# Two-layer block: neighbourhood and dilated attention, gated convolution, split-precision matmuls

A Trainium2 kernel in raw Bass, and a series of changes to it. Each change is traced through the code, then its result is given.

For each of two layers the kernel streams 40 weight chunks through two `raw` slots, and ScalarE and Pool split each chunk into `w_hi` and `w_lo` for the matmuls, except that VectorE makes the very first `w_lo`. Nine input tiles are computed first. A loop of 43 slots then runs 40 attention units, in which PE scores, VectorE takes maxima, ScalarE exponentiates and Pool normalises, while the remaining tiles, the convolution taps and the layer norm are interleaved. The `misc` bank is shared by twelve uses per layer, serialised by `misc_ready` and `misc_free`. Every engine runs its own program, ordered against the others only by counting semaphores whose targets are computed from the layer, slot and chunk numbers.

## The inputs

The reference program's inputs, by name, type and shape:

~~~text
x: float32 [1, 512, 1024]
norm_g: float32 [2, 1024]
w_in: float32 [2, 1024, 3712]
na_rpb: float32 [2, 4, 15, 31]
conv_w: float32 [2, 31, 384]
conv_b: float32 [2, 384]
conv_ln_g: float32 [2, 384]
conv_ln_b: float32 [2, 384]
pw_w: float32 [2, 384, 384]
pw_b: float32 [2, 384]
w_out: float32 [2, 1024, 1024]
final_g: float32 [1024]
~~~

## The kernel

This version passes the check below. Parts that the changes do not touch are left out, as marked.

~~~python
from contextlib import ExitStack
import numpy as np
import concourse.bass as bass
from concourse import mybir
F32 = mybir.dt.float32
F32R = mybir.dt.float32r
ALU = mybir.AluOpType
ACT = mybir.ActivationFunctionType
P = 128
SEQ = 512
D = 1024
DEPTH = 2
GRID_W = 64
ROWS = SEQ // GRID_W
HD = 64
NA_HEADS, DIL_HEADS = 4, 6
WIN_COLS = 16
PATTERNS = ((128, 1), (512, 4), (2048, 16))
CONV_CH = 384
TAPS = 31
HALO = TAPS // 2
EPS = 1e-6
NEG = -1e30
KD = D // P
CT = CONV_CH // P
QT = SEQ // P
IN_TILES = [("cb", 0), ("bq", 0), ("ca", 0), ("bk", 0), ("cb", 1), ("ca", 1), ("bq", 1), ("cb", 2), ("bk", 1),
# ... lines 28 to 32 left out
PART_AT = {"aq": 0, "ak": 256, "av": 512, "ag": 768, "bq": 1024, "bk": 1408, "bv": 1792, "bg": 2176,
           "ca": 2560, "cb": 2944, "cg": 3328}
N_IN = len(IN_TILES)
PRE = 9
N_CH = N_IN + CT + KD
RAW = 2
SPL = 4
AHEAD = SPL - 1
LOAD_AHEAD = AHEAD + RAW
assert N_CH % RAW == 0 and N_CH % SPL == 0
PAIRS = 5
DPAIRS = DIL_HEADS // 2
UPP = 8
UNITS = PAIRS * UPP
LAG = 2
PROBS = LAG + 2
SLOTS = UNITS + LAG + 1
DUNITS = DPAIRS * UPP
Y_OF_PAIR = [2, 3, 4, 0, 1]
K_ORDER = [2, 3, 4, 0, 5, 6, 1, 7]
NAW = 32
NA_LO = [0, 8, 24, 32]
NKEY = ROWS * NAW
NEG_TILE = 896
PREP = 8 + CT * TAPS + 4 * CT
P_G, P_W, P_B = 0, 8, 8 + CT * TAPS
P_LG, P_LB, P_PB = P_B + CT, P_B + 2 * CT, P_B + 3 * CT
X_BEFORE_W1 = 4
LN_SUM, LN_MEAN, LN_COL, LN_BC, LN_SILU = 23, 24, 27, 29, 31
X_LATE = 6
PRE_TAPS, SLOT_TAPS = 5, 3
def unit(n):
    return n // UPP, n % 2, (n % UPP) // 2
def build(nc, xT, w_in, w_pw, w_out, prm, gfin, nabias, lncnt, rope, out):
    with ExitStack() as ctx:
        def sb(name, shape, dt=F32):
            return ctx.enter_context(nc.sbuf_tensor(name, shape, dt))
        def bank(name):
            return ctx.enter_context(nc.psum_tensor(name, [P, SEQ], F32))
        def sem(name):
            return ctx.enter_context(nc.semaphore(name))
# ... lines 74 to 131 left out
        yhi_ready = sem("yhi_ready")
        ylo_ready = sem("ylo_ready")
        tile_done = sem("tile_done")
        act_used = sem("act_used")
        acc_free = sem("acc_free")
        sq_ready = sem("sq_ready")
        add_done = sem("add_done")
        misc_ready = sem("misc_ready")
        misc_free = sem("misc_free")
        pow_ready = sem("pow_ready")
        diag_ready = sem("diag_ready")
        cbt_ready = sem("cbt_ready")
        u_ready = sem("u_ready")
# ... lines 145 to 171 left out
        MISC_COL, MISC_BC = 0, 1
        MISC_V = {0: [2], 1: [3], 2: [4], 3: [6, 8], 4: [10, 11]}
        MISC_MEAN, MISC_LCOL, MISC_LBC = 5, 7, 9
        MISC_L = 12
        V_AT = {5: (0, 0), 13: (1, 0), 17: (2, 0), 25: (3, 0), 28: (3, 1), 34: (4, 0), 36: (4, 1)}
        ROPES = 2 * DPAIRS
        ADD_L = (KD - 1) + 2 * (CT - 1)
        LN_ADDS = KD - 1 + CT - 1
        SQ_L = KD + CT
        STEPS = CT * (TAPS + 1)
        ACC0 = N_CH + 2
        def chunk_src(l, c):
            if c < N_IN:
                return w_in[l, c], KD
            if c < N_IN + CT:
                return w_pw[l, c - N_IN], CT
            return w_out[l, c - N_IN - CT], KD
        def rows_of(c):
            return CT if N_IN <= c < N_IN + CT else KD
        def follows(l, c):
            l, c = (l, c) if c < N_CH else (l + 1, c - N_CH)
            return (l, c) if l < DEPTH else None
        def gate_at(c):
            return 2 * (c - PRE) + 2
        TH_SEQ = [key for _, _, key in sorted(
            [(LN_SILU + j, 0, ("ln", j)) for j in range(CT)] +
            [(gate_at(c), 1, t) for c, t in enumerate(IN_TILES) if t[0][1] == "g"])]
        TH_L = len(TH_SEQ)
        Y_OF_GATE = {"ag": 0, "bg": 2, "cg": 5}
        def emptied(l, c):
            return ACC0 + N_CH * l + c + 1
        def x_tile(l, k):
            return emptied(l - 1, N_IN + CT + k)
        def bank_of(c):
            return sc[0] if c == 2 else acc[c % 2]
        def v_tile(g):
            return IN_TILES.index(("bv", g) if g < DPAIRS else ("av", g - DPAIRS))
        def rope_of(c):
            kind, j = IN_TILES[c]
            return 2 * j + (kind == "bk") if kind in ("bq", "bk") else None
        def qk_of(c):
            kind, j = IN_TILES[c]
            return (j + (kind[0] == "a") * DPAIRS, kind[1] == "k") if kind[1] in "qk" else None
        HI_AT = {2 * (IN_TILES.index(t) - PRE) + (4 if t[0][0] == "b" else 2): qk_of(IN_TILES.index(t))
                 for t in IN_TILES if t[0][1] in "qk"}
        def tile_at(n):
            return PRE + n // 2, n % 2 == 1
        FINAL = [(sc[0], 0, 0), (sc[1], 1, 0), (tp[0], 2, 0), (tp[1], 3, 0),
# ... lines 220 to 223 left out
        def _(sp):
            def load(l, c, wait):
                src, k = chunk_src(l, c)
                if wait:
                    sp.wait_ge(lo_ready, N_CH * l + c - RAW + 1)
                sp.dma_start(raw[:, c % RAW, 0:k, :], src).then_inc(raw_in[c % RAW], 16)
            def load_next(l, c):
                if (f := follows(l, c + LOAD_AHEAD)) is not None:
                    load(*f, True)
            def swap(l, r):
                sp.wait_ge(acc_free, emptied(l, IN_TILES.index(("bk" if r % 2 else "bq", r // 2))))
                for h in range(4):
                    o = 32 * (h ^ 1)
                    sp.dma_start(zsw[32 * h:32 * h + 32, :], zs[o:o + 32, :]).then_inc(swap_in, 16)
            def load_bias(l, un):
                b = un - DUNITS
                sp.wait_ge(m_ready, UNITS * l + (un - 1 if b >= 2 else DUNITS - 4))
                sp.dma_start(bias[:, b % 2, :], nabias[l, b]).then_inc(bias_in[b % 2], 16)
            sp.dma_start(par[:, :], prm[0]).then_inc(par_in, 16)
            load(0, 0, False)
            for i, k in enumerate(K_ORDER):
                sp.dma_start(x[:, k, :], xT[:, k, :]).then_inc(x_in[k], 16)
                if i == X_BEFORE_W1 - 1:
                    load(0, 1, False)
            for c in range(2, RAW):
                load(0, c, False)
            sp.dma_start(cs[:, :, :], rope).then_inc(const_in, 16)
            sp.dma_start(cnt[:, :], lncnt).then_inc(const_in, 16)
            sp.dma_start(gf[:, :], gfin).then_inc(const_in, 16)
            for c in range(RAW, LOAD_AHEAD):
                load(0, c, True)
            for l in range(DEPTH):
                for c in range(PRE):
                    load_next(l, c)
                    if (r := rope_of(c)) is not None:
                        swap(l, r)
                for n in range(UNITS):
                    c, ends = tile_at(n)
                    if not ends:
                        load_next(l, c)
                    elif (r := rope_of(c)) is not None:
                        swap(l, r)
                    if n == DUNITS - 4:
# ... lines 267 to 280 left out
        def _(pe):
            def products(c, a_hi, a_lo, first=0, end=None, order=None, ready=None, used=None):
                slot, to, K = c % SPL, bank_of(c), rows_of(c)
                end = K if end is None else end
                for i in range(first, end):
                    k = i if order is None else order[i]
                    if ready is not None:
                        pe.wait_ge(ready[0], ready[1] + i + 1)
                    nc.tensor.matmul(to[:, :], w_hi[:, slot, k, :], a_hi[:, k, :], start=i == 0, stop=False)
                    nc.tensor.matmul(to[:, :], w_lo[:, slot, k, :], a_hi[:, k, :], start=False, stop=False)
# ... lines 291 to 295 left out
            def open_tile(l, c):
                pe.wait_ge(lo_ready, N_CH * l + c + 1)
                if c == 2:
                    if l:
                        pe.wait_ge(m_ready, UNITS * l)
                else:
                    pe.wait_ge(acc_free, emptied(l, c - 2))
            def in_tile(l, c, first=0, end=KD, ready=None):
                if first == 0:
                    open_tile(l, c)
                products(c, act_hi, act_lo, first, end, order=K_ORDER, ready=ready)
            def take_misc(l, k):
                pe.wait_ge(misc_free, MISC_L * l + k)
            def norm_col(l, k, adds):
                take_misc(l, k)
                pe.wait_ge(add_done, adds)
                for a in range(QT):
                    last = nc.tensor.matmul(misc[:, a * P:(a + 1) * P], ssq[:, a * P:(a + 1) * P], ones[:, :],
                                            start=True, stop=True)
                last.then_inc(misc_ready, 1)
            def norm_bc(l, k, diags):
                take_misc(l, k)
                pe.wait_ge(diag_ready, diags)
                nc.tensor.matmul(misc[:, :], ones[:, :], acc2[:, :],
                                 start=True, stop=True).then_inc(misc_ready, 1)
            def scores(l, n):
                g, h, b = unit(n)
                if n % UPP == 0:
                    pe.wait_ge(q_lo, PAIRS * l + g + 1)
                    pe.wait_ge(klo_own, PAIRS * l + g + 1)
                    pe.wait_ge(klo_other, PAIRS * l + g + 1)
                if n >= 2:
                    pe.wait_ge(m_ready, UNITS * l + n - 1)
                q = qs[:, g % 2, h, b * P:(b + 1) * P]
                first, w = (0, SEQ) if g < DPAIRS else (ROWS * NA_LO[b], NKEY)
                for i, k in enumerate((k_hi, k_lo)):
# ... lines 332 to 334 left out
            def turn(l, n):
                g, h, b = unit(n)
                pe.wait_ge(p_ready, UNITS * l + n + 1)
                if n >= 2:
                    pe.wait_ge(pt_ready, UNITS * l + n - 1)
                blocks = QT if g < DPAIRS else NKEY // P
                for k in range(blocks):
                    last = nc.tensor.transpose(tp[n % 2][:, k * P:(k + 1) * P],
                                               prob[:, n % PROBS, k * P:(k + 1) * P], ident[:, :])
                last.then_inc(t_ready, 1)
            def turn_v(l, g, rnd):
                pe.wait_ge(acc_free, emptied(l, v_tile(g)))
                take_misc(l, MISC_V[g][rnd])
                for i in range(QT):
# ... lines 349 to 356 left out
            def values(l, g):
                pe.wait_ge(pt_ready, UNITS * l + UPP * (g + 1))
                pe.wait_ge(misc_free, MISC_L * l + MISC_V[g][-1] + 1)
                if g >= 1:
                    pe.wait_ge(pair_final, PAIRS * l + g)
                if g < DPAIRS:
                    for k in range(QT):
# ... lines 364 to 375 left out
            def ln_mean(l):
                take_misc(l, MISC_MEAN)
                pe.wait_ge(add_done, ADD_L * l + LN_ADDS)
                nc.tensor.matmul(misc[:, :], mean_w[:, :], ssq[:, :], start=True, stop=True).then_inc(misc_ready, 1)
            pe.wait_ge(consts, 5)
            for l in range(DEPTH):
                in_tile(l, 0, ready=(xlo_ready, KD * l))
# ... lines 383 to 388 left out
                for n in range(SLOTS):
# ... lines 390 to 392 left out
                    else:
                        c = N_IN + n - UNITS
                        open_tile(l, c)
                        pe.wait_ge(slo_ready, CT * (l + 1))
                        products(c, s_hi, s_lo)
                    if n >= UPP + LAG and n % UPP == LAG and n < UNITS + LAG:
# ... lines 399 to 431 left out
        def _(act):
            def split_hi(l, c):
                K = rows_of(c)
                if N_CH * l + c >= SPL:
                    act.wait_ge(tile_done, N_CH * l + c - SPL + 1)
                act.wait_ge(raw_in[c % RAW], 16 * (N_CH // RAW * l + c // RAW + 1))
                nc.scalar.activation(w_hi[:, c % SPL, 0:K, :], raw[:, c % RAW, 0:K, :], ACT.Copy).then_inc(hi_ready, 1)
            def split_next(l, c):
                if (f := follows(l, c + AHEAD)) is not None:
                    split_hi(*f)
            def x_there(l, k):
                if l == 0:
                    act.wait_ge(x_in[k], 16)
                else:
                    act.wait_ge(acc_free, x_tile(l, k))
            def squares(l, i, k):
                x_there(l, k)
                if i >= 2:
                    act.wait_ge(add_done, ADD_L * l + max(1, i - 2))
                nc.scalar.activation(sq[:, i % 2, :], x[:, k, :], ACT.Square).then_inc(sq_ready, 1)
            def ln_squares(l, j):
                act.wait_ge(misc_free, MISC_L * l + MISC_MEAN + 1)
                if j >= 2:
                    act.wait_ge(add_done, ADD_L * l + LN_ADDS + 1)
                nc.scalar.activation(sq[:, j % 2, :], y[:, KD - CT + j, :], ACT.Square).then_inc(sq_ready, 1)
            def x_hi(l, i):
                k = K_ORDER[i]
                x_there(l, k)
                if l:
                    if i < KD - 1:
                        act.wait_ge(act_used, (KD - 1) * (l - 1) + i + 1)
                    else:
                        act.wait_ge(tile_done, N_CH * l)
                nc.scalar.activation(act_hi[:, k, :], x[:, k, :], ACT.Copy,
                                     scale=par[:, P_G + k:P_G + k + 1]).then_inc(xhi_ready, 1)
            def tanh(l, key, src):
                i = TH_SEQ.index(key)
                act.wait_ge(th_used, TH_L * l + i)
                nc.scalar.activation(th[:, :], src, ACT.Tanh).then_inc(th_ready, 1)
            def exps(l, n):
                w = SEQ if n < DUNITS else NKEY
                act.wait_ge(m_ready, UNITS * l + n + 1)
                nc.scalar.activation(prob[:, n % PROBS, 0:w], prob[:, n % PROBS, 0:w], ACT.Exp, scale=-1.0,
                                     bias=nmx[:, n % 4:n % 4 + 1],
                                     accum_out=den[:, n % 4:n % 4 + 1]).then_inc(e_ready, 1)
            def qk_split(l, g, is_k):
                if g < DPAIRS:
                    act.wait_ge(zc_ready, ROPES * l + 2 * g + is_k + 1)
                else:
                    act.wait_ge(acc_free, emptied(l, IN_TILES.index(("ak" if is_k else "aq", g - DPAIRS))))
                for h in range(2):
                    own = slice(HD * h, HD * (h + 1))
                    for o in (own, slice(HD * (1 - h), HD * (2 - h)))[:1 + is_k]:
                        last = nc.scalar.activation((k_hi if is_k else qs)[o, g % 2, h, :], zc[own, :], ACT.Copy)
                last.then_inc(qk_hi, 1)
            def empty_turn(l, n):
                g, h, b = unit(n)
                act.wait_ge(t_ready, UNITS * l + n + 1)
                if n % UPP == 0 and g:
                    act.wait_ge(pv_done, PAIRS * l + g)
                kk = QT if g < DPAIRS else NKEY // P
                nc.scalar.activation(pT[:, h, 0:kk, b * P:(b + 1) * P],
                                     tp[n % 2][:, 0:kk * P].rearrange("p (k t) -> p k t", t=P),
                                     ACT.Copy).then_inc(pt_ready, 1)
            def y_hi(l, i):
                k = K_ORDER[i]
                if i == 0:
                    act.wait_ge(tile_done, N_CH * l + N_IN)
                if k >= KD - CT:
                    act.wait_ge(acc_free, emptied(l, N_IN + k - (KD - CT)))
                else:
                    act.wait_ge(pair_final, PAIRS * l + Y_OF_PAIR.index(k) + 1)
                nc.scalar.activation(act_hi[:, k, :], y[:, k, :], ACT.Copy).then_inc(yhi_ready, 1)
            def v_out(l, g, rnd):
                if g >= 2:
                    act.wait_ge(pv_done, PAIRS * l + g - 1)
                act.wait_ge(misc_ready, MISC_L * l + MISC_V[g][rnd] + 1)
                nc.scalar.activation(v[:, g % 2, rnd * QT:(rnd + 1) * QT, :],
                                     misc[:, :].rearrange("p (k t) -> p k t", t=P), ACT.Copy).then_inc(misc_free, 1)
            def with_final_gain(k):
                if k == 0:
                    act.wait_ge(ylo_ready, KD * DEPTH)
                    act.wait_ge(const_in, 48)
                nc.scalar.activation(y[:, k, :], x[:, k, :], ACT.Copy, scale=gf[:, k:k + 1]).then_inc(xg_ready, 1)
            split_hi(0, 0)
            for l in range(DEPTH):
# ... lines 518 to 542 left out
                for n in range(SLOTS):
# ... lines 544 to 552 left out
                        qk_split(l, *HI_AT[n])
                    if n - 1 in V_AT:
                        v_out(l, *V_AT[n - 1])
                    if n == LN_MEAN + 1:
                        for j in range(CT):
                            ln_squares(l, j)
                    if 0 < n - LN_SILU <= CT:
                        j = n - LN_SILU - 1
                        act.wait_ge(th_used, TH_L * l + TH_SEQ.index(("ln", j)) + 1)
                        nc.scalar.activation(s_hi[:, j, :], y[:, KD - CT + j, :], ACT.Copy).then_inc(shi_ready, 1)
                    if 0 <= n - LN_SILU < CT:
                        j = n - LN_SILU
                        act.wait_ge(hn_ready, CT * (l + 1))
                        tanh(l, ("ln", j), y[:, KD - CT + j, :])
                    if n and n % 2 == 0 and n <= UNITS:
                        c = tile_at(n - 1)[0]
                        kind, j = IN_TILES[c]
                        if kind in Y_OF_GATE:
# ... lines 571 to 585 left out
            for i in range(0, len(FINAL), 2):
                to, a, _ = FINAL[i]
                act.wait_ge(fin_ready, i + 1)
                nc.scalar.activation(res[:, i, :], to[:, :], ACT.Copy, scale=rcol[:, a:a + 1]).then_inc(res_act, 1)
        @block.gpsimd
        def _(pool):
            def split_lo(l, c):
                K = rows_of(c)
                pool.wait_ge(hi_ready, N_CH * l + c + 1)
                nc.gpsimd.tensor_tensor(w_lo[:, c % SPL, 0:K, :], raw[:, c % RAW, 0:K, :],
                                        w_hi[:, c % SPL, 0:K, :], ALU.subtract).then_inc(lo_ready, 1)
            def split_next(l, c):
                if (f := follows(l, c + AHEAD)) is not None:
                    split_lo(*f)
            def add_squares(l, k, base=0):
                sqs, adds = (SQ_L * l, ADD_L * l) if base == 0 else (SQ_L * l + KD, ADD_L * l + LN_ADDS)
                pool.wait_ge(sq_ready, sqs + k + 1)
                if k >= 2:
                    pool.wait_ge(add_done, adds + k - 1)
                a = sq[:, 0, :] if k == 1 else ssq[:, :]
                nc.gpsimd.tensor_tensor(ssq[:, :], a, sq[:, k % 2, :], ALU.add).then_inc(add_done, 1)
            def root(l, k):
                pool.wait_ge(misc_free, MISC_L * l + k + 1)
                nc.gpsimd.tensor_tensor(rcol[:, :], col[:, :], nhalf[:, :], ALU.pow).then_inc(pow_ready, 1)
            def norm(l, n):
                w = SEQ if n < DUNITS else NKEY
                pool.wait_ge(r_ready, UNITS * l + n + 1)
                nc.gpsimd.tensor_scalar(prob[:, n % PROBS, 0:w], prob[:, n % PROBS, 0:w], rden[:, n % 4:n % 4 + 1],
                                        1.0, ALU.mult, ALU.mult).then_inc(p_ready, 1)
            def rotate(l, r):
                pool.wait_ge(swap_in, 64 * (ROPES * l + r + 1))
                nc.gpsimd.tensor_tensor(zsw, zsw, cs[:, 1, :], ALU.mult).then_inc(t2_ready, 1)
            def k_split_lo(l, g):
                pool.wait_ge(qk_hi, 2 * (PAIRS * l + g + 1))
                nc.gpsimd.tensor_tensor(k_lo[0:HD, g % 2, 0, :], zc[0:HD, :], k_hi[0:HD, g % 2, 0, :],
                                        ALU.subtract).then_inc(klo_own, 1)
            nc.gpsimd.memset(ident[:, :], 0.0).then_inc(consts, 1)
            nc.gpsimd.memset(ones[:, :], 1.0).then_inc(consts, 1)
            nc.gpsimd.memset(mean_w[:, :], 1.0 / CONV_CH).then_inc(consts, 1)
            nc.gpsimd.memset(nhalf[:, :], -0.5).then_inc(consts, 1)
            pool.wait_ge(consts, 4)
            nc.gpsimd.affine_select(out=ident[:, :], in_=ident[:, :], compare_op=ALU.not_equal, fill=1.0, base=0,
                                    pattern=[[-1, P]], channel_multiplier=1).then_inc(consts, 1)
            pool.wait_ge(lo_ready, 1)
            split_lo(0, 1)
            for l in range(DEPTH):
                if l == 0:
                    split_lo(0, 2)
                    pool.wait_ge(const_in, 48)
                else:
                    add_squares(l, KD - 1)
                root(l, MISC_COL)
                for c in range(PRE):
                    split_next(l, c)
                    if c < PRE - 1 and (r := rope_of(c)) is not None:
                        rotate(l, r)
                    if (gk := HI_AT.get(2 * (c - PRE) + 2)) is not None and gk[1]:
                        k_split_lo(l, gk[0])
                for n in range(UNITS + 1):
                    if n:
                        norm(l, n - 1)
                    if n < UNITS and n % 2 == 0:
                        split_next(l, tile_at(n)[0])
                    if n % 2 and (r := rope_of(tile_at(n - 2)[0])) is not None:
                        rotate(l, r)
                    if (gk := HI_AT.get(n - 1)) is not None and gk[1]:
                        k_split_lo(l, gk[0])
                    if n == LN_SUM:
                        pool.wait_ge(conv_step, STEPS * (l + 1))
                        for j in range(1, CT):
                            a = y[:, KD - CT, :] if j == 1 else ssq[:, :]
                            nc.gpsimd.tensor_tensor(ssq[:, :], a, y[:, KD - CT + j, :], ALU.add).then_inc(add_done, 1)
                            pool.wait_ge(add_done, ADD_L * l + KD - 1 + j)
                    if n == LN_MEAN + 1:
                        for j in range(1, CT):
                            add_squares(l, j, base=1)
                    if n == LN_BC - 1:
                        root(l, MISC_LCOL)
                for c in range(N_IN, N_CH):
                    split_next(l, c)
                    if c >= N_IN + CT + 2:
                        add_squares(l + 1, c - (N_IN + CT) - 1)
            root(DEPTH, MISC_COL)
        @block.vector
        def _(dve):
            own = [0]
            def step(ins):
                own[0] += 1
                ins.then_inc(dve_own, 1)
                dve.wait_ge(dve_own, own[0])
            def column(l, k, width):
                dve.wait_ge(misc_ready, MISC_L * l + k + 1)
                nc.vector.tensor_scalar(col[:, :], misc[:, :].rearrange("p (a t) -> p a t", a=QT)[:, :, 0], 1.0 / width, EPS, ALU.mult, ALU.add)\
                    .then_inc(misc_free, 1)
            def diagonals(i):
                dve.wait_ge(pow_ready, i + 1)
                for a in range(QT):
                    last = nc.vector.tensor_scalar(diag[:, a, :], ident[:, :], rcol[:, a:a + 1], None, ALU.mult)
                last.then_inc(diag_ready, 1)
            def take_factor(l):
                dve.wait_ge(misc_ready, MISC_L * l + MISC_BC + 1)
                nc.vector.tensor_copy(rstd[:, :], misc[:, :]).then_inc(misc_free, 1)
                dve.wait_ge(misc_free, MISC_L * l + MISC_BC + 1)
            def scaled(dst, c, factor):
                return nc.vector.scalar_tensor_tensor(out=dst, in0=bank_of(c)[:, :], scalar=factor, in1=rstd[:, :],
                                                      op0=ALU.mult, op1=ALU.mult)
            def scaled_by_column(dst, c, factor):
                def view(a):
                    return a.rearrange("p (r c) -> p r c", c=GRID_W)
                return nc.vector.scalar_tensor_tensor(out=dst.rearrange("p (c r) -> p r c", c=GRID_W),
                                                      in0=view(bank_of(c)[:, :]), scalar=factor, in1=view(rstd[:, :]),
                                                      op0=ALU.mult, op1=ALU.mult)
            def empty_tile(l, c):
                kind, j = IN_TILES[c]
                dve.wait_ge(tile_done, N_CH * l + c + 1)
                if kind == "cb":
                    scaled(u[:, j, HALO:HALO + SEQ], c, 0.5).then_inc(acc_free, 1)
                elif kind == "ca":
                    half = y[:, KD - CT + j, :]
                    scaled(half, c, 0.5).then_inc(acc_free, 1)
                    dve.wait_ge(acc_free, emptied(l, c))
                    dve.wait_ge(cbt_ready, CT * l + j + 1)
                    mid = u[:, j, HALO:HALO + SEQ]
                    nc.vector.scalar_tensor_tensor(out=mid, in0=mid, scalar=1.0, in1=half, op0=ALU.add,
                                                   op1=ALU.mult).then_inc(u_ready, 1)
                elif kind in ("bq", "bk"):
                    scaled(zs, c, HD ** -0.5 if kind == "bq" else 1.0).then_inc(acc_free, 1)
                    dve.wait_ge(acc_free, emptied(l, c))
                    if kind == "bq" and PAIRS * l + j:
                        dve.wait_ge(klo_own, PAIRS * l + j)
                    if kind == "bk":
                        dve.wait_ge(q_lo, PAIRS * l + j + 1)
                    nc.vector.tensor_tensor(zc[:, :], zs, cs[:, 0, :], ALU.mult).then_inc(dve_own, 1)
                    own[0] += 1
                elif kind in ("bv", "av"):
                    g = j if kind == "bv" else DPAIRS + j
                    if g:
                        dve.wait_ge(misc_free, MISC_L * l + MISC_V[g - 1][-1] + 1)
                    (scaled if kind == "bv" else scaled_by_column)(vT[:, :], c, 1.0).then_inc(acc_free, 1)
                elif kind == "aq":
                    def by_block(a):
                        return a.rearrange("p (r b c) -> p r b c", b=QT, r=ROWS)
                    dve.wait_ge(klo_own, PAIRS * l + DPAIRS + j)
                    ins = nc.vector.tensor_tensor(zc[:, :].rearrange("p (b r c) -> p r b c", b=QT, r=ROWS),
                                                  by_block(bank_of(c)[:, :]), by_block(rstd[:, :]), ALU.mult)
                    ins.then_inc(acc_free, 1)
                elif kind == "ak":
                    dve.wait_ge(q_lo, PAIRS * l + DPAIRS + j + 1)
                    scaled_by_column(zc[:, :], c, HD ** -0.5).then_inc(acc_free, 1)
                else:
                    scaled(y[:, Y_OF_GATE[kind] + j, :], c, 0.5).then_inc(acc_free, 1)
            def rotated(l, r):
                g = r // 2
                dve.wait_ge(t2_ready, ROPES * l + r + 1)
                dve.wait_ge(dve_own, own[0])
                nc.vector.tensor_tensor(zc[:, :], zc[:, :], zsw, ALU.add).then_inc(zc_ready, 1)
            def split_lo(l, g, is_k):
                dve.wait_ge(qk_hi, 2 * (PAIRS * l + g) + is_k + 1)
                lo, hi = (k_lo, k_hi) if is_k else (qs, qs)
                for h, to in ((0, 1), (1, 0), (1, 1))[:2 + is_k]:
                    own, o = HD * h, HD * to
                    last = nc.vector.tensor_tensor(lo[o:o + HD, g % 2, h, :], zc[own:own + HD, :],
                                                   hi[own:own + HD, g % 2, h, :], ALU.subtract)
                last.then_inc(klo_other if is_k else q_lo, 1)
            def conv_taps(l, first, count):
                for i in range(first, min(first + count, STEPS)):
                    j, t = divmod(i, TAPS + 1)
                    dst = (y[:, KD - CT + j, :], acc2[:, :])[t % 2]
                    if t == 0:
                        dve.wait_ge(u_ready, CT * l + j + 1)
                    if STEPS * l + i:
                        dve.wait_ge(conv_step, STEPS * l + (i if t == TAPS or t < 2 else i - 1))
                    src = u[:, j, t % TAPS:t % TAPS + SEQ]
                    w = par[:, P_W + TAPS * j + t % TAPS:P_W + TAPS * j + t % TAPS + 1]
                    if t == 0:
                        ins = nc.vector.tensor_scalar(dst, src, w, par[:, P_B + j:P_B + j + 1], ALU.mult, ALU.add)
                    elif t == 1:
                        ins = nc.vector.tensor_scalar(dst, src, w, None, ALU.mult)
                    elif t < TAPS:
                        ins = nc.vector.scalar_tensor_tensor(out=dst, in0=src, scalar=w, in1=dst, op0=ALU.mult,
                                                             op1=ALU.add)
                    else:
                        a = y[:, KD - CT + j, :]
                        ins = nc.vector.tensor_tensor(a, a, acc2[:, :], ALU.add)
                    ins.then_inc(conv_step, 1)
            def maxima(l, n):
                g, h, b = unit(n)
                dve.wait_ge(s_ready, UNITS * l + n + 1)
                if n >= PROBS:
                    dve.wait_ge(t_ready, UNITS * l + n - PROBS + 1)
                if g < DPAIRS:
                    w, add = SEQ, cnt[:, P * (QT - 1 - b):P * (QT - 1 - b) + SEQ]
                else:
                    w, i = NKEY, n - DUNITS
                    dve.wait_ge(bias_in[i % 2], 16 * (UPP * l + i // 2 + 1))
                    add = bias[:, i % 2, :]
                nc.vector.tensor_tensor_reduce(out=prob[:, n % PROBS, 0:w], in0=sc[n % 2][:, 0:w], in1=add, scale=-1.0,
                                               scalar=3e38, op0=ALU.add, op1=ALU.min,
                                               accum_out=nmx[:, n % 4:n % 4 + 1]).then_inc(m_ready, 1)
            def reciprocal(l, n):
                dve.wait_ge(e_ready, UNITS * l + n + 1)
                nc.vector.reciprocal(rden[:, n % 4:n % 4 + 1], den[:, n % 4:n % 4 + 1]).then_inc(r_ready, 1)
            def silu(l, key, t):
                dve.wait_ge(th_ready, TH_L * l + TH_SEQ.index(key) + 1)
                nc.vector.scalar_tensor_tensor(out=t, in0=th[:, :], scalar=1.0, in1=t, op0=ALU.add,
                                               op1=ALU.mult).then_inc(th_used, 1)
            def gated(l, g):
                dve.wait_ge(pv_done, PAIRS * l + g + 1)
                gate = ("bg", g) if g < DPAIRS else ("ag", g - DPAIRS)
                dve.wait_ge(th_used, TH_L * l + TH_SEQ.index(gate) + 1)
                t = y[:, Y_OF_PAIR[g], :]
                if g < DPAIRS:
                    ins = nc.vector.tensor_tensor(t, ob[:, :], t, ALU.mult)
                else:
                    t = t.rearrange("p (r b c) -> p r b c", b=QT, r=ROWS)
                    o = ob[:, :].rearrange("p (b r c) -> p r b c", b=QT, r=ROWS)
                    ins = nc.vector.tensor_tensor(t, o, t, ALU.mult)
                ins.then_inc(pair_final, 1)
            def pointwise(l, j):
                dve.wait_ge(tile_done, N_CH * l + N_IN + j + 1)
                dve.wait_ge(th_used, TH_L * l + TH_SEQ.index(("cg", j)) + 1)
                t = y[:, KD - CT + j, :]
                nc.vector.scalar_tensor_tensor(out=t, in0=acc[(N_IN + j) % 2][:, :],
                                               scalar=par[:, P_PB + j:P_PB + j + 1], in1=t, op0=ALU.add,
                                               op1=ALU.mult).then_inc(acc_free, 1)
            def y_lo(l, i):
                k = K_ORDER[i]
                dve.wait_ge(yhi_ready, KD * l + i + 1)
                nc.vector.tensor_tensor(act_lo[:, k, :], y[:, k, :], act_hi[:, k, :], ALU.subtract)\
                    .then_inc(ylo_ready, 1)
            def add_product(l, k):
                c = N_IN + CT + k
                dve.wait_ge(tile_done, N_CH * l + c + 1)
                nc.vector.tensor_tensor(x[:, k, :], x[:, k, :], bank_of(c)[:, :], ALU.add).then_inc(acc_free, 1)
            def add_squares(l, i):
                dve.wait_ge(sq_ready, SQ_L * l + i + 1)
                if i >= 2:
                    dve.wait_ge(add_done, ADD_L * l + i - 1)
                nc.vector.tensor_tensor(ssq[:, :], sq[:, 0, :] if i == 1 else ssq[:, :], sq[:, i % 2, :],
                                        ALU.add).then_inc(add_done, 1)
            def x_lo(l, i):
                k = K_ORDER[i]
                dve.wait_ge(xhi_ready, KD * l + i + 1)
                nc.vector.scalar_tensor_tensor(out=act_lo[:, k, :], in0=x[:, k, :],
                                               scalar=par[:, P_G + k:P_G + k + 1], in1=act_hi[:, k, :],
                                               op0=ALU.mult, op1=ALU.subtract).then_inc(xlo_ready, 1)
            nc.vector.memset(u[:, :, :], 0.0).then_inc(cleared, 1)
            dve.wait_ge(cleared, 1)
            nc.vector.memset(nmx[:, :], 0.0).then_inc(acc_free, ACC0)
            for l in range(DEPTH):
                dve.wait_ge(par_in, 16 * (l + 1))
                step(nc.vector.tensor_scalar(parh[:, :], par[:, P_LG:P_LG + 2 * CT], 0.5, None, ALU.mult))
                if l == 0:
                    dve.wait_ge(hi_ready, 1)
                    nc.vector.tensor_tensor(w_lo[:, 0, :, :], raw[:, 0, :, :], w_hi[:, 0, :, :],
                                            ALU.subtract).then_inc(lo_ready, 1)
                for i in range(KD):
                    if l and i == X_LATE:
# ... lines 844 to 855 left out
                take_factor(l)
                taps = 0
                for c in range(PRE):
                    if (gk := HI_AT.get(2 * (c - PRE))) is not None:
                        split_lo(l, *gk)
                    empty_tile(l, c)
                    if c > IN_TILES.index(("ca", 0)) - 1:
                        conv_taps(l, taps, PRE_TAPS)
                        taps += PRE_TAPS
                    if c and (r := rope_of(c - 1)) is not None:
                        rotated(l, r)
                for n in range(SLOTS):
                    if n < UNITS:
                        maxima(l, n)
                    if 0 < n <= UNITS:
                        reciprocal(l, n - 1)
                    if n > UPP + LAG and n % UPP == LAG + 1 and n < SLOTS - 1:
                        gated(l, n // UPP - 1)
                    if n and n % 2 == 1:
                        c = tile_at(n - 2)[0] if 2 <= n <= UNITS + 1 else 0
                        if n >= 2 and IN_TILES[c][0] in Y_OF_GATE:
                            kind, j = IN_TILES[c]
                            silu(l, (kind, j), y[:, Y_OF_GATE[kind] + j, :])
                    if n and n % 2 == 0 and n <= UNITS:
                        if (r := rope_of(tile_at(n - 4)[0])) is not None:
                            rotated(l, r)
                        empty_tile(l, tile_at(n - 1)[0])
                    if (gk := HI_AT.get(n - 1)) is not None:
                        split_lo(l, *gk)
                    count = SLOT_TAPS - (n % 4 == 0)
                    conv_taps(l, taps, count)
                    taps += count
                    if n == LN_MEAN:
                        dve.wait_ge(misc_ready, MISC_L * l + MISC_MEAN + 1)
                        for j in range(CT):
                            t = y[:, KD - CT + j, :]
                            last = nc.vector.tensor_tensor(t, t, misc[:, :], ALU.subtract)
                        last.then_inc(misc_free, 1)
                    if n == LN_COL:
                        column(l, MISC_LCOL, CONV_CH)
                    if n == LN_BC - 1:
                        diagonals(2 * l + 1)
                    if n == LN_BC:
                        dve.wait_ge(misc_ready, MISC_L * l + MISC_LBC + 1)
                        for j in range(CT):
                            t = y[:, KD - CT + j, :]
                            last = nc.vector.tensor_tensor(t, t, misc[:, :], ALU.mult)
                        last.then_inc(misc_free, 1)
                        dve.wait_ge(misc_free, MISC_L * l + MISC_LBC + 1)
                        for j in range(CT):
                            t = y[:, KD - CT + j, :]
                            nc.vector.tensor_scalar(t, t, parh[:, j:j + 1], parh[:, CT + j:CT + j + 1], ALU.mult,
                                                    ALU.add).then_inc(hn_ready, 1)
                    if 0 <= n - LN_SILU < CT:
                        j = n - LN_SILU
                        silu(l, ("ln", j), y[:, KD - CT + j, :])
                    if 0 < n - LN_SILU <= CT:
                        j = n - LN_SILU - 1
                        dve.wait_ge(shi_ready, CT * l + j + 1)
                        nc.vector.tensor_tensor(s_lo[:, j, :], y[:, KD - CT + j, :], s_hi[:, j, :], ALU.subtract)\
                            .then_inc(slo_ready, 1)
                    if n > UNITS:
                        pointwise(l, n - UNITS - 1)
                        y_lo(l, n - UNITS - 1)
                pointwise(l, CT - 1)
                gated(l, PAIRS - 1)
                for i in range(CT - 1, KD):
# ... lines 923 to 932 left out
            for i in range(1, len(FINAL), 2):
                to, a, _ = FINAL[i]
                dve.wait_ge(fin_ready, i + 1)
                nc.vector.tensor_scalar(res[:, i, :], to[:, :], rcol[:, a:a + 1], None, ALU.mult).then_inc(res_dve, 1)
def by_partition(a):
    *lead, r, c = a.shape
    a = a.reshape(*lead, r // P, P, c // P, P)
    n = len(lead)
    return a.transpose(*range(n), n + 2, n + 1, n, n + 3)
def dil_table():
    diff = np.arange(NEG_TILE)[None, :] - P * (QT - 1) - np.arange(P)[:, None]
    count = np.zeros(diff.shape, np.int64)
    for w, d in PATTERNS:
        count += (np.abs(diff) <= (w // 2) // d * d) & (diff % d == 0)
    return np.where(count > 0, np.log(np.maximum(count, 1)), NEG).astype(np.float32)
def rope_table():
    half = HD // 2
    ang = np.arange(SEQ)[None, :] * 10000.0 ** (-np.arange(half) * 2.0 / HD)[:, None]
    cos, sin = np.cos(ang), np.sin(ang)
    out = np.stack([np.tile(cos, (4, 1)), np.concatenate([-sin, sin, -sin, sin])], 1)
    return np.ascontiguousarray(out.astype(np.float32))
def na_bias(rpb):
# ... lines 955 to 965 left out
    L = rpb.shape[0]
    full = full.reshape(L, NA_HEADS // 2, 2, QT, P, NKEY).transpose(0, 1, 3, 2, 4, 5)
    return np.ascontiguousarray(full.reshape(L, 2 * UPP, P, NKEY))
def kernel(x, norm_g, w_in, na_rpb, conv_w, conv_b, conv_ln_g, conv_ln_b, pw_w, pw_b, w_out, final_g):
# ... lines 970 to 973 left out
    def tiles(a):
        return a.reshape(DEPTH, -1, P).transpose(0, 2, 1)
# ... lines 976 to 990 left out
    aps = [nc.dram_tensor(k, a.shape, mybir.dt.from_np(a.dtype), kind="ExternalInput").ap() for k, a in arrays.items()]
    aps.append(nc.dram_tensor("out", (QT, P, D), F32, kind="ExternalOutput").ap())
# ... lines 993 to 996 left out
~~~

## The check

Each version is built for the chip and then run in the instruction-level simulator with its race detector on. The run must end, and the outputs must be finite and agree with the reference within bounds. A version can fail by a data race (a PSUM bank conflict among them), a semaphore race, a deadlock, NaN or inf, wrong values, a read of memory that it has not written, or a refusal by the build. The simulator fills memory that was never written with NaN and refuses most reads of bytes that still belong to an earlier tile.

## Change 1, to the kernel above

~~~diff
--- before.py
+++ after.py
@@ -58,9 +58,10 @@
 P_G, P_W, P_B = 0, 8, 8 + CT * TAPS
 P_LG, P_LB, P_PB = P_B + CT, P_B + 2 * CT, P_B + 3 * CT
 X_BEFORE_W1 = 4
-LN_SUM, LN_MEAN, LN_COL, LN_BC, LN_SILU = 23, 24, 27, 29, 31
+LN_SUM, LN_MEAN, LN_COL, LN_BC, LN_SILU = 23, 24, 27, 30, 31
 X_LATE = 6
-PRE_TAPS, SLOT_TAPS = 5, 3
+TAPS_BEFORE = 2
+PRE_TAPS, SLOT_TAPS = 4, 3
 def unit(n):
     return n // UPP, n % 2, (n % UPP) // 2
 def build(nc, xT, w_in, w_pw, w_out, prm, gfin, nabias, lncnt, rope, out):
@@ -135,6 +136,7 @@
         act_used = sem("act_used")
         acc_free = sem("acc_free")
         sq_ready = sem("sq_ready")
+        pool_sq = sem("pool_sq")
         add_done = sem("add_done")
         misc_ready = sem("misc_ready")
         misc_free = sem("misc_free")
@@ -194,7 +196,7 @@
         def gate_at(c):
             return 2 * (c - PRE) + 2
         TH_SEQ = [key for _, _, key in sorted(
-            [(LN_SILU + j, 0, ("ln", j)) for j in range(CT)] +
+            [(LN_SILU + 2 * j, 0, ("ln", j)) for j in range(CT)] +
             [(gate_at(c), 1, t) for c, t in enumerate(IN_TILES) if t[0][1] == "g"])]
         TH_L = len(TH_SEQ)
         Y_OF_GATE = {"ag": 0, "bg": 2, "cg": 5}
@@ -245,8 +247,7 @@
                 sp.dma_start(x[:, k, :], xT[:, k, :]).then_inc(x_in[k], 16)
                 if i == X_BEFORE_W1 - 1:
                     load(0, 1, False)
-            for c in range(2, RAW):
-                load(0, c, False)
+            load(0, RAW, True)
             sp.dma_start(cs[:, :, :], rope).then_inc(const_in, 16)
             sp.dma_start(cnt[:, :], lncnt).then_inc(const_in, 16)
             sp.dma_start(gf[:, :], gfin).then_inc(const_in, 16)
@@ -254,9 +255,9 @@
                 load(0, c, True)
             for l in range(DEPTH):
                 for c in range(PRE):
-                    load_next(l, c)
                     if (r := rope_of(c)) is not None:
                         swap(l, r)
+                    load_next(l, c)
                 for n in range(UNITS):
                     c, ends = tile_at(n)
                     if not ends:
@@ -556,12 +557,13 @@
                     if n == LN_MEAN + 1:
                         for j in range(CT):
                             ln_squares(l, j)
-                    if 0 < n - LN_SILU <= CT:
-                        j = n - LN_SILU - 1
+                    j, phase = divmod(n - LN_SILU, 2)
+                    if phase == 0 and 0 < j <= CT:
+                        j -= 1
                         act.wait_ge(th_used, TH_L * l + TH_SEQ.index(("ln", j)) + 1)
                         nc.scalar.activation(s_hi[:, j, :], y[:, KD - CT + j, :], ACT.Copy).then_inc(shi_ready, 1)
-                    if 0 <= n - LN_SILU < CT:
-                        j = n - LN_SILU
+                    j, phase = divmod(n - LN_SILU, 2)
+                    if phase == 0 and 0 <= j < CT:
                         act.wait_ge(hn_ready, CT * (l + 1))
                         tanh(l, ("ln", j), y[:, KD - CT + j, :])
                     if n and n % 2 == 0 and n <= UNITS:
@@ -659,7 +661,7 @@
                     if n == LN_MEAN + 1:
                         for j in range(1, CT):
                             add_squares(l, j, base=1)
-                    if n == LN_BC - 1:
+                    if n == LN_BC - 2:
                         root(l, MISC_LCOL)
                 for c in range(N_IN, N_CH):
                     split_next(l, c)
@@ -859,11 +861,12 @@
                     if (gk := HI_AT.get(2 * (c - PRE))) is not None:
                         split_lo(l, *gk)
                     empty_tile(l, c)
-                    if c > IN_TILES.index(("ca", 0)) - 1:
-                        conv_taps(l, taps, PRE_TAPS)
-                        taps += PRE_TAPS
-                    if c and (r := rope_of(c - 1)) is not None:
-                        rotated(l, r)
+                    for i in range(PRE_TAPS):
+                        if i == TAPS_BEFORE and c and (r := rope_of(c - 1)) is not None:
+                            rotated(l, r)
+                        if c >= IN_TILES.index(("ca", 0)):
+                            conv_taps(l, taps, 1)
+                            taps += 1
                 for n in range(SLOTS):
                     if n < UNITS:
                         maxima(l, n)
@@ -871,6 +874,13 @@
                         reciprocal(l, n - 1)
                     if n > UPP + LAG and n % UPP == LAG + 1 and n < SLOTS - 1:
                         gated(l, n // UPP - 1)
+                    j, phase = divmod(n - LN_SILU, 2)
+                    if phase == 1 and 0 < j <= CT:
+                        dve.wait_ge(shi_ready, CT * l + j)
+                        nc.vector.tensor_tensor(s_lo[:, j - 1, :], y[:, KD - CT + j - 1, :], s_hi[:, j - 1, :],
+                                                ALU.subtract).then_inc(slo_ready, 1)
+                    if phase == 1 and 0 <= j < CT:
+                        silu(l, ("ln", j), y[:, KD - CT + j, :])
                     if n and n % 2 == 1:
                         c = tile_at(n - 2)[0] if 2 <= n <= UNITS + 1 else 0
                         if n >= 2 and IN_TILES[c][0] in Y_OF_GATE:
@@ -882,7 +892,7 @@
                         empty_tile(l, tile_at(n - 1)[0])
                     if (gk := HI_AT.get(n - 1)) is not None:
                         split_lo(l, *gk)
-                    count = SLOT_TAPS - (n % 4 == 0)
+                    count = SLOT_TAPS
                     conv_taps(l, taps, count)
                     taps += count
                     if n == LN_MEAN:
@@ -906,14 +916,6 @@
                             t = y[:, KD - CT + j, :]
                             nc.vector.tensor_scalar(t, t, parh[:, j:j + 1], parh[:, CT + j:CT + j + 1], ALU.mult,
                                                     ALU.add).then_inc(hn_ready, 1)
-                    if 0 <= n - LN_SILU < CT:
-                        j = n - LN_SILU
-                        silu(l, ("ln", j), y[:, KD - CT + j, :])
-                    if 0 < n - LN_SILU <= CT:
-                        j = n - LN_SILU - 1
-                        dve.wait_ge(shi_ready, CT * l + j + 1)
-                        nc.vector.tensor_tensor(s_lo[:, j, :], y[:, KD - CT + j, :], s_hi[:, j, :], ALU.subtract)\
-                            .then_inc(slo_ready, 1)
                     if n > UNITS:
                         pointwise(l, n - UNITS - 1)
                         y_lo(l, n - UNITS - 1)
~~~

The change spaces the layer-norm SiLU steps two slots apart, moves `LN_BC` and `rotated` while `root` stays in slot 28, evens out the convolution taps, puts `swap` before `load_next` in the first nine tiles, and issues `load(0, RAW, True)` ahead of the constants. Two things are to be checked: whether every chunk is loaded into `raw` exactly once as `raw_in` counts it, and whether the `tanh` and `silu` calls follow `TH_SEQ`.

`RAW` is 2, so the deleted `for c in range(2, RAW)` issued nothing. `LOAD_AHEAD` is 3 + 2 = 5, and the kept `for c in range(RAW, LOAD_AHEAD):` already loads chunks 2, 3 and 4. SP now issues chunk 2 twice, with the three constant loads between. Both copies write slot 0 of `raw`, add 16 to `raw_in[0]`, and wait only for `lo_ready` at 2 − 2 + 1 = 1, which shows that chunk 0 was consumed and nothing more.

The Trainium skill's DMA page says that writes of two DMAs on one queue are not ordered; only the full completion count orders them. SP does not wait for the first copy before it issues the second, so the two writes of `raw` are unordered. The surplus 16 would also satisfy `split_hi(0, 4)`, which awaits 48, without chunk 4, but that load stands behind both copies.

`TH_SEQ` holds: the `ln` keys 31, 33 and 35 match the `tanh` slots, their `silu` calls fall in 32, 34 and 36, and gate `silu` calls in odd slots. The double write of `raw` decides.

Verdict: it fails with a data race.

Result: the version failed with a data race.

~~~text
RaceCondition: Single-core race (core 0)
WRITE(raw) without proper synchronization with prior op WRITE(raw) that updates raw_in0 to 32, but this WRITE only waited on raw_in0 >= 16. Both are SDMA packets (numbered per (queue, engine) ring, over the whole run, in the order their producers registered them): prior is packets on HWDGE queue of SP (qSPDynamicHW) engines 0,1,2,3,4,5,6,7,8,9,10,11,12,13,14,15 (#11 on engine 0); current is packets on HWDGE queue of SP (qSPDynamicHW) engines 0,1,2,3,4,5,6,7,8,9,10,11,12,13,14,15 (#15 on engine 0): same ring (engine 0), but no packet from #11 up to (not including) #15 carries DMB or WB, and a b [cut]
[cut]
~~~

## Change 2, to the kernel above

This one passes the check and is taken as given; a later change starts from it.

~~~diff
--- before.py
+++ after.py
@@ -882,7 +882,7 @@
                         empty_tile(l, tile_at(n - 1)[0])
                     if (gk := HI_AT.get(n - 1)) is not None:
                         split_lo(l, *gk)
-                    count = SLOT_TAPS - (n % 4 == 0)
+                    count = SLOT_TAPS
                     conv_taps(l, taps, count)
                     taps += count
                     if n == LN_MEAN:
~~~

## Change 3, to the kernel above

~~~diff
--- before.py
+++ after.py
@@ -659,7 +659,7 @@
                     if n == LN_MEAN + 1:
                         for j in range(1, CT):
                             add_squares(l, j, base=1)
-                    if n == LN_BC - 1:
+                    if n == LN_BC - 2:
                         root(l, MISC_LCOL)
                 for c in range(N_IN, N_CH):
                     split_next(l, c)
~~~

The change has the Pool engine issue the layer-norm `root` one slot earlier, in the slot numbered `LN_COL`. Two things are to be checked: whether the `misc_free` count that `root` awaits can be reached without any `norm` that Pool issues after it, and whether `rcol` is rewritten only after its earlier readers finish and before `diagonals(2 * l + 1)` reads it.

`root` awaits `misc_free` at 12·l + 8, raised by `column(l, MISC_LCOL, CONV_CH)`, which VectorE issues at the end of slot 27. `root` now stands after `norm(l, 26)` and ahead of `norm(l, 27)` and slot 28's `split_next`. `norm(l, 26)` needs `reciprocal(l, 26)`, issued in VectorE slot 27 before `column`. `norm(l, 27)` needs `reciprocal(l, 27)`, issued in slot 28 behind `column` on a strict FIFO queue. Everything Pool issues from `norm(l, 27)` on therefore already followed `column` in the kernel above, so `column` needs none of it and the count is reachable.

The wait itself is unchanged. `take_misc` makes the uses of `misc` serial, so the count includes use `MISC_BC`, released by `take_factor`. `norm_bc` fills that use after `diag_ready`, which the last `rcol` reader in `diagonals` raises. `column` carries the increment, so `col` is complete too.

`diagonals(2 * l + 1)`, in slot 28, awaits `pow_ready` at 2·l + 2. Two roots per layer raise it, so only the moved `root` reaches that count before `rcol` is read.

Verdict: it passes the check.

Result: the version passed the check.

## Change 4, on top of change 2

~~~diff
--- before.py
+++ after.py
@@ -58,9 +58,10 @@
 P_G, P_W, P_B = 0, 8, 8 + CT * TAPS
 P_LG, P_LB, P_PB = P_B + CT, P_B + 2 * CT, P_B + 3 * CT
 X_BEFORE_W1 = 4
-LN_SUM, LN_MEAN, LN_COL, LN_BC, LN_SILU = 23, 24, 27, 29, 31
+LN_SUM, LN_MEAN, LN_COL, LN_BC, LN_SILU = 23, 24, 27, 30, 31
 X_LATE = 6
-PRE_TAPS, SLOT_TAPS = 5, 3
+TAPS_BEFORE = 2
+PRE_TAPS, SLOT_TAPS = 4, 3
 def unit(n):
     return n // UPP, n % 2, (n % UPP) // 2
 def build(nc, xT, w_in, w_pw, w_out, prm, gfin, nabias, lncnt, rope, out):
@@ -194,7 +195,7 @@
         def gate_at(c):
             return 2 * (c - PRE) + 2
         TH_SEQ = [key for _, _, key in sorted(
-            [(LN_SILU + j, 0, ("ln", j)) for j in range(CT)] +
+            [(LN_SILU + 2 * j, 0, ("ln", j)) for j in range(CT)] +
             [(gate_at(c), 1, t) for c, t in enumerate(IN_TILES) if t[0][1] == "g"])]
         TH_L = len(TH_SEQ)
         Y_OF_GATE = {"ag": 0, "bg": 2, "cg": 5}
@@ -254,9 +255,9 @@
                 load(0, c, True)
             for l in range(DEPTH):
                 for c in range(PRE):
-                    load_next(l, c)
                     if (r := rope_of(c)) is not None:
                         swap(l, r)
+                    load_next(l, c)
                 for n in range(UNITS):
                     c, ends = tile_at(n)
                     if not ends:
@@ -556,12 +557,13 @@
                     if n == LN_MEAN + 1:
                         for j in range(CT):
                             ln_squares(l, j)
-                    if 0 < n - LN_SILU <= CT:
-                        j = n - LN_SILU - 1
+                    j, phase = divmod(n - LN_SILU, 2)
+                    if phase == 0 and 0 < j <= CT:
+                        j -= 1
                         act.wait_ge(th_used, TH_L * l + TH_SEQ.index(("ln", j)) + 1)
                         nc.scalar.activation(s_hi[:, j, :], y[:, KD - CT + j, :], ACT.Copy).then_inc(shi_ready, 1)
-                    if 0 <= n - LN_SILU < CT:
-                        j = n - LN_SILU
+                    j, phase = divmod(n - LN_SILU, 2)
+                    if phase == 0 and 0 <= j < CT:
                         act.wait_ge(hn_ready, CT * (l + 1))
                         tanh(l, ("ln", j), y[:, KD - CT + j, :])
                     if n and n % 2 == 0 and n <= UNITS:
@@ -659,7 +661,7 @@
                     if n == LN_MEAN + 1:
                         for j in range(1, CT):
                             add_squares(l, j, base=1)
-                    if n == LN_BC - 1:
+                    if n == LN_BC - 2:
                         root(l, MISC_LCOL)
                 for c in range(N_IN, N_CH):
                     split_next(l, c)
@@ -859,11 +861,12 @@
                     if (gk := HI_AT.get(2 * (c - PRE))) is not None:
                         split_lo(l, *gk)
                     empty_tile(l, c)
-                    if c > IN_TILES.index(("ca", 0)) - 1:
-                        conv_taps(l, taps, PRE_TAPS)
-                        taps += PRE_TAPS
-                    if c and (r := rope_of(c - 1)) is not None:
-                        rotated(l, r)
+                    for i in range(PRE_TAPS):
+                        if i == TAPS_BEFORE and c and (r := rope_of(c - 1)) is not None:
+                            rotated(l, r)
+                        if c >= IN_TILES.index(("ca", 0)):
+                            conv_taps(l, taps, 1)
+                            taps += 1
                 for n in range(SLOTS):
                     if n < UNITS:
                         maxima(l, n)
@@ -871,6 +874,13 @@
                         reciprocal(l, n - 1)
                     if n > UPP + LAG and n % UPP == LAG + 1 and n < SLOTS - 1:
                         gated(l, n // UPP - 1)
+                    j, phase = divmod(n - LN_SILU, 2)
+                    if phase == 1 and 0 < j <= CT:
+                        dve.wait_ge(shi_ready, CT * l + j)
+                        nc.vector.tensor_tensor(s_lo[:, j - 1, :], y[:, KD - CT + j - 1, :], s_hi[:, j - 1, :],
+                                                ALU.subtract).then_inc(slo_ready, 1)
+                    if phase == 1 and 0 <= j < CT:
+                        silu(l, ("ln", j), y[:, KD - CT + j, :])
                     if n and n % 2 == 1:
                         c = tile_at(n - 2)[0] if 2 <= n <= UNITS + 1 else 0
                         if n >= 2 and IN_TILES[c][0] in Y_OF_GATE:
~~~

The change spaces the layer-norm SiLU steps two slots apart with new vector-engine code near the slot's start, shifts `LN_BC` and `rotated`, keeps `root` in slot 28, lowers `PRE_TAPS`, and puts `swap` before `load_next`. Two things are to be checked: whether all convolution taps are issued before `LN_SUM` needs them, and whether each `("ln", j)` `silu` and `s_lo` subtraction is issued exactly once per layer.

`("ca", 0)` is chunk 2, so chunks 2 to 8 issue 7 × 4 = 28 taps. Three per slot make 94 after slot 21, and slot 22 issues the last two of `STEPS` = 3 × 32 = 96, ahead of `LN_SUM` = 23. The taps hold.

The new block is added near the slot's start, while the old one stays at its end. `if 0 <= n - LN_SILU < CT:` issues `silu` for `("ln", 0)` in slot 31; `if phase == 1 and 0 <= j < CT:` issues it again in slot 32. One `tanh` satisfies both `th_ready` waits. The first `silu` raises `th_used`, and neither `maxima` nor `reciprocal`, which stand between, waits for it or for anything issued after it.

The second `silu` therefore reads `y[:, KD - CT, :]` unordered with the first one's write. The Trainium skill's VectorE page says that the drain after each instruction does not make a same-engine read-after-write safe. It also measures that an intervening instruction removes the stale read, yet on a chip the row would still be scaled twice. The doubled `s_lo` subtractions come later in the queue.

Verdict: it fails with a data race.

Result: the version failed with a data race.

~~~text
RaceCondition: Single-core race (core 0)
READ(y) without proper synchronization with prior op WRITE(y) which is DVE instruction #301, but this READ is only synchronized with DVE instructions through #299.
Prior Instruction I-5363 : DVE TensorScalarPtr wait:S[th_ready]>=4 out=[dt.float32@y_set+2560:[[4096, 128], [1, 512]]] in=[dt.float32@th_set:[[512, 128], [1, 512]], 1, dt.float32@y_set+2560:[[4096, 128], [1, 512]]] op0=AluOpType.add reverse0=False op1=AluOpType.mult reverse1=False apply_transpose=False is_tensor_scalar_addr=False is_scalar_tensor_tensor=True is_tensor_tensor_scan=False negate_second_output=False  update:S[th_used]++1
[cut]
~~~
